# A change to a kernel

A Trainium2 kernel in Tile. Each change is traced through the code before it is run; then its result is given, and at the end why.

## The inputs

From the reference program:

~~~python
D_MODEL = 1024
BATCH = 1
SEQ = 512
DEPTH = 1
DEC_BATCH = 1
DEC_SEQ = 512
PAST_LEN = 128
A_HEADS = 8
A_HEAD_DIM = 64
A_WIDTH = A_HEADS * A_HEAD_DIM
DECAY_LORA = 64
ICLR_LORA = 64
GATE_LORA = 160
GN_EPS = 64e-5
B_HEADS = 8
Q_RANK = 256
KV_RANK = 128
QK_NOPE = 64
QK_ROPE = 32
V_DIM = 64
B_WIDTH = B_HEADS * V_DIM
ROPE_THETA = 10000.0
Q_BLOCK = 128
D_FF = ((8 * D_MODEL // 3 + 255) // 256) * 256
RMS_EPS = 1e-6
SHIFT_WIDTH = 3 * A_WIDTH + 2 * DECAY_LORA + 2 * ICLR_LORA + GATE_LORA
IN_SPLITS = (2 * D_MODEL, SHIFT_WIDTH, Q_RANK, KV_RANK, QK_ROPE)
N_IN = sum(IN_SPLITS)
A_SPLITS = (A_WIDTH, A_WIDTH, A_WIDTH, DECAY_LORA, DECAY_LORA, ICLR_LORA, ICLR_LORA, GATE_LORA)
kernel_name = "hybrid_rwkv7_mla_gated_encoder"
_drawn_inputs = setup_inputs
def setup_inputs(seed: int = 0) -> dict:
    key = jax.random.key(seed)
    ks = jax.random.split(key, 32)
    f32 = jnp.float32
    def nrm(k, shape, scale):
        return jax.random.normal(k, shape, f32) * scale
    return {
        "x_prompt": nrm(ks[0], (BATCH, SEQ, D_MODEL), 1.0),
        "x_sample": nrm(ks[1], (DEC_BATCH, DEC_SEQ, D_MODEL), 1.0),
        "norm_mix_g": 1.0 + nrm(ks[2], (DEPTH, D_MODEL), 0.02),
        "w_in": nrm(ks[3], (DEPTH, D_MODEL, N_IN), D_MODEL ** -0.5),
        "shift_mu": 0.3 + nrm(ks[4], (DEPTH, 2, SHIFT_WIDTH), 0.1),
        "decay_w2": nrm(ks[5], (DEPTH, 2, DECAY_LORA, A_WIDTH), 0.1 * DECAY_LORA ** -0.5),
        "decay_w0": nrm(ks[6], (DEPTH, 2, A_WIDTH), 1.0),
        "iclr_a2": nrm(ks[7], (DEPTH, 2, ICLR_LORA, A_WIDTH), 0.1 * ICLR_LORA ** -0.5),
        "iclr_a0": nrm(ks[8], (DEPTH, 2, A_WIDTH), 0.5),
        "gate_g2": nrm(ks[9], (DEPTH, GATE_LORA, A_WIDTH), GATE_LORA ** -0.5),
        "k_k": 0.85 + nrm(ks[10], (DEPTH, A_WIDTH), 0.05),
        "k_a": 1.0 + nrm(ks[11], (DEPTH, A_WIDTH), 0.05),
        "r_k": nrm(ks[12], (DEPTH, A_HEADS, A_HEAD_DIM), 0.1),
        "gn_g": 1.0 + nrm(ks[13], (DEPTH, A_WIDTH), 0.02),
        "gn_b": nrm(ks[14], (DEPTH, A_WIDTH), 0.02),
        "w_oa": nrm(ks[15], (DEPTH, A_WIDTH, D_MODEL), A_WIDTH ** -0.5),
        "q_norm_g": 1.0 + nrm(ks[16], (DEPTH, Q_RANK), 0.02),
        "w_uq": nrm(ks[17], (DEPTH, Q_RANK, B_HEADS * (QK_NOPE + QK_ROPE)), Q_RANK ** -0.5),
        "kv_norm_g": 1.0 + nrm(ks[18], (DEPTH, KV_RANK), 0.02),
        "w_ukv": nrm(ks[19], (DEPTH, KV_RANK, B_HEADS * (QK_NOPE + V_DIM)), KV_RANK ** -0.5),
        "w_ob": nrm(ks[20], (DEPTH, B_WIDTH, D_MODEL), B_WIDTH ** -0.5),
        "w_out": nrm(ks[21], (DEPTH, D_MODEL, D_MODEL), D_MODEL ** -0.5),
        "norm_ffn_g": 1.0 + nrm(ks[22], (DEPTH, D_MODEL), 0.02),
        "w_gu": nrm(ks[23], (DEPTH, D_MODEL, 2 * D_FF), D_MODEL ** -0.5),
        "w_down": nrm(ks[24], (DEPTH, D_FF, D_MODEL), D_FF ** -0.5),
        "final_norm_g": 1.0 + nrm(ks[25], (D_MODEL,), 0.02),
    }
def setup_inputs(seed=0):
    import zlib
    import numpy as np
    out = dict(_drawn_inputs(seed))
    spreads = {}
    factors = {'norm_mix_g': 4.338,
     'decay_w2': 8.0,
     'iclr_a2': 6.636,
     'k_k': 31.681,
     'gn_g': 119.031,
     'gn_b': 125.605,
     'q_norm_g': 8.0,
     'kv_norm_g': 8.0,
     'norm_ffn_g': 15.726,
     'final_norm_g': 22.095}
    for name, (base, spread) in spreads.items():
        noise = np.random.default_rng([zlib.crc32(name.encode()), seed]).standard_normal(out[name].shape)
        drawn = base * np.exp(spread * noise) if base else spread * noise
        out[name] = __import__('jax').numpy.asarray(drawn.astype(out[name].dtype))
    for name, factor in factors.items():
        out[name] = (out[name] * factor).astype(out[name].dtype)
    return out
~~~

## The kernel

This version passes the check below. Parts that the changes do not touch are left out, as marked.

~~~python
import math
from contextlib import ExitStack
import numpy as np
import concourse.bass as bass
import concourse.tile as tile
from concourse import mybir
from concourse._compat import with_exitstack
F32 = mybir.dt.float32
F32R = mybir.dt.float32r
AF = mybir.ActivationFunctionType
ALU = mybir.AluOpType
AX = mybir.AxisListType
PSUM = bass.MemoryType.PSUM
DRAM = bass.MemoryType.DRAM
P = 128
NB = 2
S = 512
D = 1024
KD = D // P
FF = 2816
NFF = FF // P
CH = 64
NCH = S // CH
NPAIR = 4
KAPPA = math.exp(-0.5)
RMS_EPS = 1e-6
GN_EPS = 64e-5
QSCALE = 96 ** -0.5
C_GMIX, C_GFFN, C_MU0, C_MU1, C_KK, C_KA, C_RK, C_GNG, C_GNB, C_W0, C_A0, C_QG, C_KVG = (
    0, 8, 16, 32, 48, 52, 56, 60, 64, 68, 76, 84, 86)
NCOL = 87
NF = 4
NST = 1
PSTAG = ("mg", 2)
ALAG = 2
NSTART = 27
L1, L2, L3 = 0.8, 0.7, 0.9
TL = 42
SLACK = 1.4
SLS = 1.4
PB = (4, 1)
PCE = lambda nc: nc.gpsimd
PRE = lambda nc: nc.vector
QLE = lambda nc: nc.vector
NT = 2
NBLK = 6
GD = 2
TCARGS = dict(schedule_with_timeline_sim=True)
LSPLIT = lambda nc: ((nc.gpsimd, 0, 16),)
T_W, T_A, T_G, T_X, T_R, T_K, T_V = 0, 1, 2, 3, 4, 8, 12
@with_exitstack
def trunk(ctx, tc, outs, x, w_in, w2, g2, w_uq, w_ukk, w_ukv, w_oab, w_out, w_gu, w_down,
# ... lines 53 to 55 left out
    def pool(stack, name, bufs=1, **kw):
        return stack.enter_context(tc.tile_pool(name=name, bufs=bufs, reuse_waits="tile", **kw))
    def ppool(stack, name, bufs=1):
        return stack.enter_context(tc.tile_pool(name=name, bufs=bufs, space=PSUM, reuse_waits="tile"))
    pe = {"cost": 0.0, "now": 0.0, "pin": False}
    def pin(ins, cost):
        if pe["pin"]:
            tc.keep_in_program_order(ins)
        pe["cost"] += cost
    def mm(out, lhsT, rhs, start=True, stop=True, **kw):
        n = math.prod(rhs.shape[1:]) * (1 if rhs.dtype == F32R else 4) / 2400
        pin(nc.tensor.matmul(out, lhsT, rhs, start=start, stop=stop, **kw), n if out.shape[0] > 64 else n / 2)
    def tr4(ps, src):
        for t in range(4):
            pin(nc.tensor.transpose(ps[:, t * P:(t + 1) * P], src(t), idn), P / 1200)
    def split(hi, lo, src, eng=None):
        nc.scalar.copy(hi, src)
        (eng or nc.vector).tensor_sub(lo, src, hi)
    def mm3(out, whi, wlo, xhi, xlo, start=True, stop=True, **kw):
        mm(out, whi, xhi, start=start, stop=False, **kw)
        yield 0
        mm(out, whi, xlo, start=False, stop=False, **kw)
        yield 0
        mm(out, wlo, xhi, start=False, stop=stop, **kw)
        yield 0
    const = pool(ctx, "const")
    dram = pool(ctx, "dram", space=DRAM)
    col = const.tile([P, NCOL], F32, name="col")
    nc.sync.dma_start(col, cols)
    idn = const.tile([P, P], F32, name="idn")
    nc.sync.dma_start(idn, ident)
    def cc(i, n=1, rows=slice(0, P)):
        return col[rows, i:i + n]
    c0 = const.tile([P, 16], F32, name="c0")
    half = const.tile([P, 16], F32, name="half")
    oka = const.tile([P, 4], F32, name="oka")
# ... lines 92 to 95 left out
    ones = const.tile([P, 1], F32, name="ones")
    nc.gpsimd.memset(ones, 1.0)
    mhalf = const.tile([P, 16], F32, name="mhalf")
    nc.gpsimd.memset(mhalf, -0.5)
    rwkv_in = [[dram.tile([P, 8, S], F32, name=f"rwkv_in{b}{p}") for p in range(NPAIR)] for b in range(NB)]
    gate_d = [[dram.tile([P, 2, S], F32, name=f"gate_d{b}{j}") for j in range(KD)] for b in range(NB)]
    o_d = [[dram.tile([P, S], F32, name=f"o_d{b}{p}") for p in range(NPAIR)] for b in range(NB)]
    y_d = [[dram.tile([P, S], F32, name=f"y_d{b}{p}") for p in range(NPAIR)] for b in range(NB)]
    def rstd_cols(dst, ss, n, scale, eps):
        nc.vector.tensor_scalar(dst, ss, scale, eps, op0=ALU.mult, op1=ALU.add)
        nc.gpsimd.tensor_tensor(dst, dst, mhalf[:, :n], op=ALU.pow)
    def row_stats(pp, sq, nh, name):
        ps = pp.tile([P, 512], F32, tag="mg", name=f"ss_{name}")
        sel = blk2sb if nh == 2 else ones
        for t in range(4):
            mm(ps[:, t * nh:(t + 1) * nh], sq[:, t * P:(t + 1) * P], sel)
        return ps[:, :4 * nh]
    def bcast_rows(sp, pp, rn, nh, name, rbtag):
        rb = sp.tile([P, S], F32, tag=rbtag[0], bufs=rbtag[1], name=f"rb_{name}")
        rb = rb.rearrange("p (t h c) -> p t h c", t=4, h=nh)
        nc.scalar.copy(rb, rn.rearrange("p (t h) -> p t h", t=4).unsqueeze(3).to_broadcast([P, 4, nh, P // nh]))
        ps = pp.tile([P, 512], F32, tag="mg", name=f"rbp_{name}")
        tr4(ps, lambda t: rb[:, t].rearrange("p h c -> p (h c)"))
        return ps
# ... lines 120 to 148 left out
    msk = cp.tile([P, P], F32, name="msk")
    nc.sync.dma_start(msk, mask2)
    rst = cp.tile([P, S], F32, name="rst")
    nc.sync.dma_start(rst, reset)
    b64 = cp.tile([P, P], F32, name="b64")
    nc.sync.dma_start(b64, blk64)
    blk2sb = cp.tile([P, 2], F32, name="blk2sb")
# ... lines 156 to 158 left out
    def pf(name):
        return psf.tile([P, S], F32, tag="f", bufs=NF, name=name)
    def mg(name):
        return psf.tile([P, S], F32, tag="mg", bufs=2, name=name)
    class _MG:
        def tile(self, shape, dt, tag=None, name=None):
            return mg(name)
    class _PS:
        def tile(self, shape, dt, tag=None, name=None):
            return psf.tile([P, S], F32, tag=PSTAG[0], bufs=PSTAG[1], name=name)
    class _PF:
        def tile(self, shape, dt, tag=None, name=None):
            return pf(name)
    e_d = [dram.tile([32, CH, CH], F32, name=f"e_d{i}") for i in range(2)]
    nt_d = [dram.tile([32, CH, CH], F32, name=f"nt_d{i}") for i in range(2)]
    bo_d = [[dram.tile([P, S], F32, name=f"bo_d{b}{p}") for p in range(NPAIR)] for b in range(NB)]
    mla_d = [dram.tile([P, 3, S], F32, name=f"mla_d{b}") for b in range(NB)]
    kr_d = [dram.tile([64, S], F32, name=f"kr_d{b}") for b in range(NB)]
# ... lines 177 to 180 left out
    h_hi = [hp.tile([P, KD, S], F32R, name=f"h_hi{b}") for b in range(NB)]
    h_lo = [hp.tile([P, KD, S], F32R, name=f"h_lo{b}") for b in range(NB)]
    wp = pool(hst, "w1", side="right")
    def norm_T(t, xt, sp, newps, gcol, hi, lo, name):
        ss = sp.tile([P, 1], F32, tag="nss", bufs=4, name=f"nss_{name}{t}")
        ht = sp.tile([P, D], F32, tag="nh", bufs=2, name=f"nh_{name}{t}")
# ... lines 187 to 189 left out
        ts = slice(t * P, (t + 1) * P)
        for g in range(2):
# ... lines 192 to 194 left out
            sc = sp.tile([P, 4, P], F32, tag="nsc", bufs=2, name=f"nsc_{name}{t}{g}")
# ... lines 196 to 199 left out
    def proj(ti, name):
        res = [pf(f"pj_{name}{b}") for b in range(NB)]
        wt = []
        for q in range(2):
            raw = wp.tile([P, 4 * P], F32, tag="wraw", bufs=2, name=f"wraw_{name}{q}")
            nc.sync.dma_start(raw, w_in[ti][:, q * 512:(q + 1) * 512])
            hi = wp.tile([P, 4 * P], F32R, tag="whi", bufs=2, name=f"whi_{name}{q}")
            lo = wp.tile([P, 4 * P], F32R, tag="wlo", bufs=2, name=f"wlo_{name}{q}")
# ... lines 208 to 216 left out
    def sh(name):
        return wp.tile([P, S], F32, tag="sh", bufs=2, name=name)
    def shifted(out, ps, ti, rows=slice(0, P)):
        nc.scalar.activation(out[rows], ps[rows], AF.Copy, scale=c0[rows, ti:ti + 1])
        nc.vector.scalar_tensor_tensor(out=out[rows, 1:S], in0=ps[rows, 0:S - 1], scalar=cc(C_MU0 + ti, 1, rows),
                                       in1=out[rows, 1:S], op0=ALU.mult, op1=ALU.add)
        nc.vector.scalar_tensor_tensor(out=out[rows, 0:S - 1], in0=ps[rows, 1:S], scalar=cc(C_MU1 + ti, 1, rows),
                                       in1=out[rows, 0:S - 1], op0=ALU.mult, op1=ALU.add)
    def rkv_tiles(p):
        for i, ti in enumerate((T_R, T_K, T_V)):
            for b, ps in enumerate((yield from proj(7 + 3 * p + i, f"rkv{p}{i}"))):
                t = sh(f"shr{p}{i}{b}")
                shifted(t, ps, ti + p)
                nc.sync.dma_start(rwkv_in[b][p][:, i], t)
    def gate_tile(j, e):
        for b, ps in enumerate((yield from proj(19 + 2 * j + e, f"gt{j}{e}"))):
            t = sh(f"gtt{j}{e}{b}")
            nc.scalar.activation(t, ps, AF.Tanh, scale=0.5)
            nc.sync.dma_start(gate_d[b][j][:, e], t)
    def mla_tiles():
        for i in range(3):
            for b, ps in enumerate((yield from proj(i, f"mla{i}"))):
                t = sh(f"mla{i}{b}")
                nc.scalar.copy(t, ps)
                nc.sync.dma_start(mla_d[b][:, i], t)
    with ExitStack() as s0:
        xp = pool(s0, "xp")
        xts = []
        for b in range(NB):
            xt = []
            for t in range(4):
                xtile = xp.tile([P, D], F32, tag="x", bufs=8, name=f"x{b}{t}")
# ... lines 249 to 254 left out
    def lora_phase():
        with ExitStack() as sl:
            lp = pool(sl, "lora")
            lw = [[lp.tile([P, S], F32R, name=f"lw{b}{i}") for i in range(2)] for b in range(NB)]
            la = [[lp.tile([P, S], F32R, name=f"la{b}{i}") for i in range(2)] for b in range(NB)]
            lg = [[lp.tile([P, S], F32R, name=f"lg{b}{i}") for i in range(2)] for b in range(NB)]
            lx = [[lp.tile([P, S], F32R, name=f"lx{b}{i}") for i in range(2)] for b in range(NB)]
            tosb = lp.tile([64, S], F32, name="tosb")
# ... lines 263 to 292 left out
            w2hi = lp.tile([P, 4, S], F32R, name="w2hi")
            w2lo = lp.tile([P, 4, S], F32R, name="w2lo")
            g2hi = lp.tile([P, 2, S], F32R, name="g2hi")
            g2lo = lp.tile([P, 2, S], F32R, name="g2lo")
            for i in range(4):
                t = lp.tile([P, S], F32, tag="raw", bufs=2, name=f"w2raw{i}")
                nc.sync.dma_start(t, w2[i])
                split(w2hi[:, i], w2lo[:, i], t)
            for i in range(2):
                t = lp.tile([P, S], F32, tag="raw", bufs=2, name=f"g2raw{i}")
                nc.sync.dma_start(t, g2[i])
                split(g2hi[:, i], g2lo[:, i], t)
            for p in range(NPAIR):
                for b in range(NB):
                    sl_p = slice(p * P, (p + 1) * P)
                    for i in range(4):
# ... lines 309 to 311 left out
                        t = lp.tile([P, S], F32, tag="lut", bufs=4, name=f"lut{b}{p}{i}")
# ... lines 313 to 321 left out
                    t = lp.tile([P, S], F32, tag="lut", bufs=4, name=f"lugt{b}{p}")
# ... lines 323 to 327 left out
    def attn_norms(ap, b):
        def nsq(nm):
            return ap.tile([P, S], F32, tag="nsq", bufs=1, name=nm)
        def normed(i0, n, gcol, dsts, nm):
            pq = ap.tile([P, n, S], F32, tag="pq", name=f"pq{nm}")
            nc.sync.dma_start(pq, mla_d[b][:, i0:i0 + n])
            rn = ap.tile([P, 8], F32, tag="rn", bufs=2, name=f"rn{nm}")
            for i in range(n):
                sq = nsq(f"sq{nm}{i}")
                nc.scalar.activation(sq, pq[:, i], AF.Square)
                yield 10 if i == 0 else 1.5
                ps = pf(f"ss_{nm}{i}")
                for t in range(4):
                    mm(ps[:, t:t + 1], sq[:, t * P:(t + 1) * P], ones)
                nc.scalar.copy(rn[:, i * 4:i * 4 + 4], ps[:, :4])
            if n == 2:
                nc.vector.tensor_add(rn[:, :4], rn[:, :4], rn[:, 4:])
            rstd_cols(rn[:, :4], rn[:, :4], 4, 1.0 / (n * P), RMS_EPS)
            yield 4
            rb = bcast_rows(ap, _PF(), rn[:, :4], 1, nm, ("qf", 1))
            for i in range(n):
                t = nsq(f"nf{nm}{i}")
                nc.vector.scalar_tensor_tensor(out=t, in0=pq[:, i], scalar=cc(gcol + i), in1=rb,
                                               op0=ALU.mult, op1=ALU.mult)
                split(*dsts[i], t)
            yield 1
        qn = [[ap.tile([P, S], F32R, tag=f"qn{i}{j}", name=f"qn{b}{i}{j}") for j in range(2)] for i in range(2)]
        yield from normed(0, 2, C_QG, qn, f"q{b}")
        kvn = [ap.tile([P, S], F32R, tag=f"kvn{j}", name=f"kvn{b}{j}") for j in range(2)]
        yield from normed(2, 1, C_KVG, [kvn], f"k{b}")
        return qn, kvn
    def attn_v(ap, b, kvn):
        wv = ap.tile([P, S], F32, tag="pr", bufs=ALAG + 1, name=f"wv{b}")
        nc.sync.dma_start(wv, w_ukv)
        wvh = ap.tile([P, S], F32R, tag="qh", bufs=2, name=f"wvh{b}")
        wvl = ap.tile([P, S], F32R, tag="ql", bufs=2, name=f"wvl{b}")
        split(wvh, wvl, wv)
        vt = ap.tile([P, 4, S], F32, tag="vt", name=f"vt{b}")
# ... lines 366 to 371 left out
        kr = ap.tile([64, S], F32, tag="pr", bufs=ALAG + 1, name=f"kr{b}")
        nc.sync.dma_start(kr, kr_d[b])
        kt = [[ap.tile([P, S], F32R, tag=f"kt{e}{j}", name=f"kt{b}{e}{j}") for j in range(2)] for e in range(2)]
# ... lines 375 to 379 left out
    def attn_k(ap, b, p, kvn):
        wk = ap.tile([P, P], F32, tag="wk", bufs=2, name=f"wk{b}{p}")
        nc.sync.dma_start(wk, w_ukk[p])
        wkh = ap.tile([P, P], F32R, tag="wkh", bufs=2, name=f"wkh{b}{p}")
        wkl = ap.tile([P, P], F32R, tag="wkl", bufs=2, name=f"wkl{b}{p}")
        split(wkh, wkl, wk)
        ps = pf(f"kps{b}{p}")
        yield from mm3(ps, wkh, wkl, kvn[0], kvn[1])
        return ps
    def attn_kt(kt, ps):
        for e in range(2):
            rows = slice(0, 64) if e == 0 else slice(64, 128)
            nc.scalar.copy(kt[e][0][rows], ps[rows])
            nc.vector.tensor_sub(kt[e][1][rows], ps[rows], kt[e][0][rows])
    def attn_q(ap, b, hd, qn, tab):
        wq = ap.tile([P, 2 * P], F32, tag="wq", bufs=2, name=f"wq{b}{hd}")
        nc.sync.dma_start(wq, w_uq[hd])
        wqh = ap.tile([P, 2 * P], F32R, tag="wqh", bufs=2, name=f"wqh{b}{hd}")
        wql = ap.tile([P, 2 * P], F32R, tag="wql", bufs=2, name=f"wql{b}{hd}")
        split(wqh, wql, wq, QLE(nc))
        ps = pf(f"qps{b}{hd}")
# ... lines 401 to 403 left out
        qf = ap.tile([P, S], F32, tag="qf", bufs=1, name=f"qf{b}{hd}")
        nc.vector.tensor_mul(qf, ps, tab[hd % 2])
        qh = ap.tile([P, S], F32R, tag="qh", bufs=2, name=f"qh{b}{hd}")
        ql = ap.tile([P, S], F32R, tag="ql", bufs=2, name=f"ql{b}{hd}")
        split(qh, ql, qf, QLE(nc))
        return qh, ql, pe["now"] + pe["cost"] + 2.6
    def attention(ap, tab):
        pending = []
        def finish():
# ... lines 413 to 428 left out
            ob = ap.tile([P, S], F32, tag="pr", bufs=ALAG + 1, name=f"ob{b}{p}")
# ... lines 430 to 432 left out
        for b in range(NB):
# ... lines 434 to 438 left out
            for hd in range(8):
                qh, ql, at = q
                e = hd % 2
                if e == 0:
                    pT = [ap.tile([P, 4, S], F32, tag="pT", bufs=2, name=f"pT{b}{hd + i}") for i in range(2)]
                for qb in range(4):
# ... lines 445 to 448 left out
                    mx = ap.tile([P, 4], F32, tag="mx", bufs=4, name=f"mx{b}{hd}{qb}")
                    nc.vector.reduce_max(mx[:, 0:1], sc, axis=AX.X)
                    nc.vector.tensor_scalar_mul(mx[:, 1:2], mx[:, 0:1], -QSCALE)
                    pr = ap.tile([P, S], F32, tag="pr", bufs=ALAG + 1, name=f"pr{b}{hd}{qb}")
# ... lines 453 to 477 left out
    zf = rp.tile([P, S], F32, tag="tmp", bufs=NT, name="zf")
    nc.gpsimd.memset(zf, 0.0)
    zr = rp.tile([P, P], mybir.dt.bfloat16, tag="zr", name="zr")
# ... lines 481 to 484 left out
    NI = 2
    HA, HB = slice(0, 64), slice(64, 128)
    Q = [slice(i * 32, i * 32 + 32) for i in range(4)]
    def tr_halves(name, src, dsts):
        ps = mg(name)
        tr4(ps, lambda t: src[:, t * P:(t + 1) * P])
        for dst, h in dsts:
            d2 = dst.rearrange("p (t o) k -> p o t k", o=2)
            for o in range(2):
                nc.scalar.copy(d2[:, o], ps[o * 64:(o + 1) * 64].rearrange("p (t c) -> p t c", t=4)[:, :, h * 64:(h + 1) * 64])
    class Unit:
        count = 0
        def __init__(self, b, p):
            self.b, self.p, self.nm = b, p, f"{b}{p}"
            self.par = Unit.count % 2
            Unit.count += 1
        def tmp(self, name):
            return rp.tile([P, S], F32, tag="tmp", bufs=NT, name=f"{name}{self.nm}")
        def prep(self, free):
            b, p, nm, tmp = self.b, self.p, self.nm, self.tmp
            kra, krb, arb, bka, bkb = [], [], [], [], []
            x3 = rp.tile([P, 3, S], F32, tag="rkv", bufs=1, name=f"rkv{nm}")
# ... lines 507 to 515 left out
            rn = rp.tile([P, 8], F32, tag="rn", bufs=2, name=f"rn{nm}")
# ... lines 517 to 520 left out
            nkk = rp.tile([P, S], F32, tag="nkk", bufs=1, name=f"nkk{nm}")
# ... lines 522 to 530 left out
            for d in range(NI):
                def rev(t):
                    return t[:, ::-1] if d else t
                c_ = tmp(f"c{d}")
                nc.sync.dma_start(c_, rwkv_in[b][p][:, 3 + d])
                a_ = rp.tile([P, S], F32, tag="a", bufs=1, name=f"a{nm}{d}")
                nc.sync.dma_start(a_, rwkv_in[b][p][:, 5 + d])
                nc.vector.tensor_tensor_scan(c_, rst, c_, 0.0, op0=ALU.mult, op1=ALU.add)
                pp_ = rp.tile([P, NCH, CH + 1], F32, tag="pp", bufs=2, name=f"pp{nm}{d}")
# ... lines 540 to 542 left out
                bt_ = rp.tile([P, S], F32, tag="bt", bufs=2, name=f"bt{nm}{d}")
                nc.vector.scalar_tensor_tensor(out=bt_, in0=rev(nkk), scalar=-1.0, in1=a_, op0=ALU.mult, op1=ALU.mult)
                nc.vector.tensor_mul(bt_, bt_, c_)
                kt_ = rp.tile([P, S], F32, tag="kt", bufs=2, name=f"kt{nm}{d}")
# ... lines 547 to 551 left out
            sva = rp.tile([P, NI, NCH, CH], F32, tag="sva", bufs=2, name=f"sva{nm}")
            svb = rp.tile([P, NI, NCH, CH], F32, tag="svb", bufs=2, name=f"svb{nm}")
            pc = rp.tile([P, NI, NCH], F32, tag="pc", bufs=2, name=f"pc{nm}")
# ... lines 555 to 557 left out
            for d, (rev, pp_, bt_, kt_) in enumerate(halves):
                ka_ = rp.tile([P, NCH, P], F32, tag="kra", bufs=4, name=f"kra{nm}{d}")
                kb_ = rp.tile([P, NCH, P], F32, tag="krb", bufs=4, name=f"krb{nm}{d}")
# ... lines 561 to 565 left out
                nt_ = rp.tile([P, NCH, CH], F32, tag="nt", bufs=1, name=f"nt{nm}{d}")
                rb_ = rp.tile([P, NCH, CH], F32, tag="arb", bufs=4, name=f"arb{nm}{d}")
# ... lines 568 to 584 left out
            for d, (rev, pp_, bt_, kt_) in enumerate(halves):
# ... lines 586 to 597 left out
                ba_ = rp.tile([P, NCH, CH], F32, tag="bka", bufs=4, name=f"bka{nm}{d}")
                bb_ = rp.tile([P, NCH, CH], F32, tag="bkb", bufs=4, name=f"bkb{nm}{d}")
# ... lines 600 to 616 left out
        def lanes(self):
            nm = self.nm
            nt, ed = nt_d[self.par], e_d[self.par]
            lane = rp.tile([P, 32, 32], F32, tag="lane", bufs=1, name=f"lane{nm}")
# ... lines 621 to 625 left out
            for eng, m0, m1 in LSPLIT(nc):
                el = rp.tile([P, m1 - m0, 32], F32, tag=f"el{m0}", bufs=1, name=f"el{nm}{m0}")
# ... lines 628 to 632 left out
            for s in range(31):
                n = 31 - s
                for eng, m0, m1, el in els:
# ... lines 636 to 638 left out
                    lt = rp.tile([P, 144], F32, tag=f"lt{m0}", bufs=1, name=f"lt{nm}{s}{m0}")
# ... lines 640 to 651 left out
        def merge(self):
# ... lines 653 to 655 left out
            for i in range(NI):
                e_ = rp.tile([P, NCH, CH], F32, tag="e", bufs=4, name=f"e{nm}{i}")
                def tmp3(name):
                    return rp.tile([P, NCH, 32], F32, tag=name, bufs=1, name=f"{name}{nm}{i}")
# ... lines 660 to 681 left out
        def state(self):
            nm, sva, svb, pc, ee = self.nm, self.sva, self.svb, self.pc, self.ee
            kra, krb, arb, bka, bkb = self.kra, self.krb, self.arb, self.bka, self.bkb
            op = psf.tile([P, S], F32, tag="o", bufs=1, name=f"o{nm}")
# ... lines 686 to 688 left out
            for c in range(NCH):
                s1 = psf.tile([P, NI, CH], F32, tag="st", bufs=NST, name=f"s1{nm}{c}")
# ... lines 691 to 693 left out
                rs_ = rp.tile([P, NI, CH], F32, tag="rs", bufs=3, name=f"rs{nm}{c}")
                nc.vector.tensor_copy(rs_, s1)
                def oslice(i):
                    cn = c if i == 0 else NCH - 1 - c
                    return slice(cn * CH, (cn + 1) * CH)
                def orev(i, t):
                    return t if i == 0 else t[:, ::-1]
# ... lines 701 to 707 left out
                if not last:
                    sp_ = rp.tile([P, NI, CH], F32, tag="rs", bufs=3, name=f"sp{nm}{c}")
# ... lines 710 to 712 left out
                s2 = psf.tile([P, NI, CH], F32, tag="st", bufs=NST, name=f"s2{nm}{c}")
# ... lines 714 to 719 left out
                if not last:
                    s3 = psf.tile([P, NI, CH], F32, tag="st", bufs=NST, name=f"s3{nm}{c}")
# ... lines 722 to 732 left out
        def post(self):
            b, p, nm = self.b, self.p, self.nm
            def tmp(name):
                return rp.tile([P, S], F32, tag="pt", bufs=1, name=f"{name}{nm}")
            os_ = rp.tile([P, S], F32, tag="os", bufs=1, name=f"os{nm}")
            nc.scalar.copy(os_, self.op)
            yield 1
            mp = psf.tile([P, S], F32, tag=PSTAG[0], bufs=PSTAG[1], name=f"mp{nm}")
# ... lines 741 to 747 left out
            rn = rp.tile([P, 8], F32, tag="rnp", bufs=2, name=f"gnr{nm}")
# ... lines 749 to 755 left out
    NU = len(units)
    def has(*k):
        return lambda: k in done
    def state_thread():
        for i in range(NU):
            yield has("merge", i)
            yield has("prep", i)
            yield 1
            yield from units[i].state()
            done.add(("state", i))
    def post_thread():
        for i in range(NU):
            yield has("state", i)
            yield from units[i].post()
            done.add(("post", i))
    def prep_thread():
        for i, (_, p) in enumerate(order):
            yield has("rkv", p)
            yield from units[i].prep(has("state", i - 2) if i > 1 else 0)
            done.add(("prep", i))
    def merge_thread():
        for i in range(NU):
            yield has("lanes", units[i].nm)
            yield "at", solved[units[i].nm]
            yield from units[i].merge()
            done.add(("merge", i))
    def fill_thread():
# ... lines 783 to 785 left out
        yield from mla_tiles()
        for j in range(KD):
            for e in range(2):
                yield from gate_tile(j, e)
        hst.close()
        with ExitStack() as sa:
            ap = pool(sa, "attn", side="right")
            tab = []
            for e, src in enumerate((te, to)):
                t = ap.tile([P, S], F32, name=f"tab{e}")
                nc.sync.dma_start(t, src)
                tab.append(t)
            yield from attention(ap, tab)
        mtiles(sw, 1, side="right")
        wop.append(pool(sw, "wo", side="right"))
        wq.append(wo_quarter(0, 0))
    def combine(b, cp_, newps, m):
        yo = [[cp_.tile([P, NPAIR, S], F32R, name=f"yo{b}{e}{j}") for j in range(2)] for e in range(2)]
        for e in (1, 0):
            for p in range(NPAIR):
                t = cp_.tile([P, S], F32, tag="ld", bufs=2, name=f"ld{b}{e}{p}")
                nc.sync.dma_start(t, (y_d, o_d)[e][b][p])
                if e == 0:
                    bg = cp_.tile([P, 2, S], F32, tag="g3", bufs=2, name=f"bg{b}{p}")
                    nc.sync.dma_start(bg[:, 0], bo_d[b][p])
                    nc.sync.dma_start(bg[:, 1], rwkv_in[b][p][:, 7])
                    nc.gpsimd.tensor_add(t, t, bg[:, 0])
                    nc.vector.tensor_mul(t, t, bg[:, 1])
                split(yo[e][0][:, p], yo[e][1][:, p], t)
        yield 8
        for j in range(KD):
            g_ = cp_.tile([P, 2, S], F32, tag="g3", bufs=2, name=f"g3{j}{b}")
            nc.sync.dma_start(g_, gate_d[b][j])
            for e in (1, 0):
                raw = cp_.tile([P, 4 * P], F32, tag="raw", bufs=2, name=f"wab{b}{j}{e}")
                nc.sync.dma_start(raw, w_oab[j][:, e * 512:(e + 1) * 512])
                wt = [cp_.tile([P, 4 * P], F32R, tag=f"w{i}", bufs=2, name=f"wab{b}{j}{e}{i}") for i in range(2)]
                split(*wt, raw)
                ps = newps(f"pab{j}{b}{e}")
                for k in range(NPAIR):
                    ws = slice(k * P, (k + 1) * P)
                    yield from mm3(ps, wt[0][:, ws], wt[1][:, ws], yo[e][0][:, k], yo[e][1][:, k],
                                   start=(k == 0), stop=(k == NPAIR - 1))
                nc.vector.scalar_tensor_tensor(out=g_[:, e], in0=g_[:, e], scalar=1.0, in1=ps,
                                               op0=ALU.add, op1=ALU.mult)
            nc.gpsimd.tensor_add(g_[:, 0], g_[:, 0], g_[:, 1])
            nc.scalar.activation(m[0][:, j], g_[:, 0], AF.Copy, scale=0.5)
            nc.vector.scalar_tensor_tensor(out=m[1][:, j], in0=g_[:, 0], scalar=0.5, in1=m[0][:, j],
                                           op0=ALU.mult, op1=ALU.subtract)
    p4 = ctx.enter_context(ExitStack())
    x2 = []
    mt = [None, None]
    m0st = ExitStack()
    def mtiles(st, b, **kw):
        mp_ = pool(st, f"m{b}", **kw)
        mt[b] = [mp_.tile([P, KD, S], F32R, name=f"m{b}{j}") for j in range(2)]
    sw = ExitStack()
    wop, wq = [], []
    def wo_quarter(b, q):
        hi = wop[0].tile([P, KD, 256], F32R, tag="woh", bufs=2, name=f"woh{b}{q}")
        lo = wop[0].tile([P, KD, 256], F32R, tag="wol", bufs=2, name=f"wol{b}{q}")
        for k2 in range(KD // 2):
            ks = slice(k2 * 2, k2 * 2 + 2)
            raw = wop[0].tile([P, 2, 256], F32, tag="raw", bufs=2, name=f"wor{b}{q}{k2}")
            nc.sync.dma_start(raw, w_out[ks, :, q * 256:(q + 1) * 256].rearrange("k p c -> p k c"))
            split(hi[:, ks], lo[:, ks], raw)
        return hi, lo
    def combine_thread():
        for i in range(NU):
            yield has("post", i)
        yield has("attn", 0)
        rst_.close()
        x2p = pool(p4, "x2p")
        x2.extend(x2p.tile([P, D], F32, name=f"x2_{t}") for t in range(8))
        for t in range(8):
            nc.sync.dma_start(x2[t], x[t // 4, (t % 4) * P:(t % 4 + 1) * P, :])
        mtiles(m0st, 0)
        with ExitStack() as s3:
            yield from combine(0, pool(s3, "c30"), mg, mt[0])
    done.add(("rkv", 0))
    drive([(200000, state_thread()), (150000, post_thread()), (120000, merge_thread()),
           (100000, prep_thread()), (0, fill_thread()), (0, combine_thread())])
    front.close()
    ps4 = ppool(p4, "ps4")
    BANKS = ("b0", "b1", "b2", "b3")
    rot = [0]
    def dn(name):
        rot[0] += 1
        return ps4.tile([P, 512], F32, tag=BANKS[rot[0] % 4], bufs=2, name=name)
    def run(gen):
        for _ in gen:
            pass
    def mm3x(*a, **kw):
        run(mm3(*a, **kw))
    def project(b, qs=range(4)):
        for q in qs:
            wh, wl = wq.pop() if wq else wo_quarter(b, q)
            for t in range(4):
                ts = slice(t * P, (t + 1) * P)
                ps = dn(f"pwo{b}{t}{q}")[:, 0:256]
                for k in range(KD):
                    mm3x(ps, mt[b][0][:, k, ts], mt[b][1][:, k, ts], wh[:, k], wl[:, k],
                         start=(k == 0), stop=(k == KD - 1))
                xv = x2[b * 4 + t][:, q * 256:(q + 1) * 256]
                nc.vector.tensor_add(xv, xv, ps)
    project(0)
    m0st.close()
    with ExitStack() as s3:
        run(combine(1, pool(s3, "c31", side="right"), dn, mt[1]))
        wq.append(wo_quarter(1, 0))
    KH = KD // 2
    def operand(pl, name):
        return [pl.tile([P, KH, S], F32R, name=f"{name}{i}") for i in range(2)]
    b1p = pool(p4, "b1p")
    B11, B21 = operand(b1p, "B11"), operand(b1p, "B21")
    fw = pool(p4, "fw")
    nst = ExitStack()
    np_ = pool(nst, "np4")
    def normed(b, t):
        xt, name = x2[b * 4 + t], f"{b}{t}"
        ss = np_.tile([P, 1], F32, tag="nss", bufs=4, name=f"nssf{name}")
        ht = np_.tile([P, D], F32, tag="nh", bufs=1, name=f"nhf{name}")
        nc.scalar.activation(ht, xt, AF.Square, accum_out=ss)
        rstd_cols(ss, ss, 1, 1.0 / D, RMS_EPS)
        nc.vector.tensor_scalar_mul(ht, xt, ss)
        res = []
        for g in range(2):
            ps = dn(f"nt_f{name}{g}")
            tr4(ps, lambda i: ht[:, (g * 4 + i) * P:(g * 4 + i + 1) * P])
            sc = np_.tile([P, KH, P], F32, tag="nsc", bufs=4, name=f"nscf{name}{g}")
            nc.vector.tensor_mul(sc, ps.rearrange("p (k t) -> p k t", k=KH),
                                 cc(C_GFFN + g * KH, KH).unsqueeze(2).to_broadcast([P, KH, P]))
            res.append(sc)
        return res
    def first_norm(t):
        ts = slice(t * P, (t + 1) * P)
        for dst, sc in zip((B11, B21), normed(0, t)):
            split(dst[0][:, :, ts], dst[1][:, :, ts], sc, nc.gpsimd)
    def second_norm(t):
        ts = slice(t * P, (t + 1) * P)
        b12, b22 = normed(1, t)
        b11h, b11l, b21h, b21l = (o[i][:, :, ts] for o in (B11, B21) for i in range(2))
        t_ = np_.tile([P, KH, P], F32, tag="nt", bufs=2, name=f"ntf{t}")
        def out(dst, src, eng):
            split(dst[0][:, :, ts], dst[1][:, :, ts], src, eng)
        out(B22, b22, nc.gpsimd)
        nc.vector.tensor_sub(t_, b12, b11h)
        nc.vector.tensor_sub(t_, t_, b11l)
        out(T1, t_, nc.gpsimd)
        nc.gpsimd.tensor_sub(b12, b22, b12)
        out(T3, b12, nc.vector)
        nc.vector.tensor_sub(t_, b22, t_)
        out(T2, t_, nc.vector)
        nc.gpsimd.tensor_sub(t_, b21h, t_)
        nc.gpsimd.tensor_add(t_, t_, b21l)
        out(T4, t_, nc.vector)
    def fw_raw(src, name):
        raw = fw.tile([P, D], F32, tag="raw", bufs=3, name=name)
        nc.sync.dma_start(raw, src)
        return raw
    def block(src, name):
        hi = fw.tile([P, 512], F32R, tag="bhi", bufs=NBLK, name=f"{name}h")
        lo = fw.tile([P, 512], F32R, tag="blo", bufs=NBLK, name=f"{name}l")
        split(hi, lo, src)
        return hi, lo
    def a_blocks(j):
        g, u = fw_raw(w_gu[j, 0], f"graw{j}"), fw_raw(w_gu[j, 1], f"uraw{j}")
        a11, a12, a21, a22 = g[:, :512], g[:, 512:], u[:, :512], u[:, 512:]
        def tmp(i):
            return fw.tile([P, 512], F32, tag="s", bufs=3, name=f"s{i}_{j}")
        yield block(a11, f"a11_{j}")
        s1, s2 = tmp(1), tmp(2)
        nc.gpsimd.tensor_add(s1, a21, a22)
        nc.gpsimd.tensor_sub(s2, s1, a11)
        yield block(s1, f"S1_{j}")
        yield block(s2, f"S2_{j}")
        yield block(a12, f"a12_{j}")
        s4 = tmp(4)
        nc.gpsimd.tensor_sub(s4, a12, s2)
        yield block(s4, f"S4_{j}")
        s3 = tmp(3)
        nc.gpsimd.tensor_sub(s3, a11, a21)
        yield block(s3, f"S3_{j}")
        yield block(a22, f"a22_{j}")
    a_d = [dram.tile([P, NB, S], F32, name=f"a_d{j}") for j in range(NFF)]
    def prod(ps, wt, op_, first):
        for k in range(KH):
            mm3x(ps, wt[0][:, k * P:(k + 1) * P], wt[1][:, k * P:(k + 1) * P], op_[0][:, k], op_[1][:, k],
                 start=(first and k == 0), stop=False, skip_group_check=True)
    ev = {}
    def bank(i, name):
        return ps4.tile([P, S], F32, tag=BANKS[i], bufs=2, name=name)
    def gate_up(j):
        blk = a_blocks(j)
        c11 = bank(0, f"pgA{j}")
        prod(c11, next(blk), B11, True)
        p1 = ev["p"].tile([P, S], F32, tag="p1", bufs=2, name=f"p1_{j}")
        nc.scalar.copy(p1, c11)
        yield
        y = bank(1, f"pgB{j}")
        prod(y, next(blk), T1, True)
        p5 = ev["p"].tile([P, S], F32, tag="p5", bufs=2, name=f"p5_{j}")
        nc.scalar.copy(p5, y)
        nc.gpsimd.tensor_add(p5, p5, p1)
        yield
        a = ev["p"].tile([P, NB, S], F32, tag="a", bufs=2, name=f"a{j}")
        x_ = bank(2, f"pgC{j}")
        prod(x_, next(blk), T2, True)
        nc.vector.tensor_add(a[:, 1], x_, p1)
        yield
        prod(c11, next(blk), B21, False)
        nc.scalar.activation(a[:, 0], c11, AF.Silu)
        yield
        prod(y, next(blk), B22, False)
        nc.vector.tensor_add(a[:, 1], a[:, 1], y)
        nc.scalar.activation(a[:, 1], a[:, 1], AF.Silu)
        yield
        prod(x_, next(blk), T3, False)
        nc.vector.tensor_add(p5, p5, x_)
        nc.vector.tensor_mul(a[:, 1], a[:, 1], p5)
        wt = next(blk)
        yield
        prod(x_, wt, T4, False)
        nc.vector.tensor_add(p1, p1, x_)
        nc.vector.tensor_mul(a[:, 0], a[:, 0], p1)
        nc.sync.dma_start(a_d[j], a)
    project(1, range(2))
    for t in range(4):
        first_norm(t)
    project(1, range(2, 4))
    sw.close()
    tp_ = ctx.enter_context(ExitStack())
    tpp = pool(tp_, "tpp", side="right")
    B22, T1, T2, T3, T4 = (operand(tpp, n) for n in ("B22", "T1", "T2", "T3", "T4"))
    for t in range(4):
        second_norm(t)
    nst.close()
    evst = ExitStack()
    ev["p"] = pool(evst, "evp")
    st = [gate_up(j) for j in range(NFF)]
    for j in range(NFF):
        for i in range(7):
            next(st[j], None)
            if j and i == 1:
                next(st[j - 1], None)
    next(st[-1], None)
    tp_.close()
    fp = pool(p4, "fp", side="right")
    groups = [[0]] + [list(range(g, min(g + GD, NFF))) for g in range(1, NFF, GD)]
    fg = fin = None
    for gi, grp in enumerate(groups):
        acts, wds = [], []
        for j in grp:
            pieces = []
            for nm, src in (("a", a_d[j].rearrange("p b s -> p (b s)")), ("d", w_down[j])):
                if gi == 0:
                    raw = fw_raw(src, f"{nm}raw{j}")
                    pieces.append([block(raw[:, i * 512:(i + 1) * 512], f"{nm}{j}{i}") for i in range(2)])
                else:
                    raw = fp.tile([P, D], F32, tag="raw", bufs=3, name=f"{nm}raw{j}")
                    nc.sync.dma_start(raw, src)
                    hi = fp.tile([P, 2, 512], F32R, tag=f"{nm}hi", bufs=4, name=f"{nm}hi{j}")
                    lo = fp.tile([P, 2, 512], F32R, tag=f"{nm}lo", bufs=4, name=f"{nm}lo{j}")
                    r2 = raw.rearrange("p (i c) -> p i c", i=2)
                    split(hi, lo, r2)
                    pieces.append([(hi[:, i], lo[:, i]) for i in range(2)])
            acts.append(pieces[0]), wds.append(pieces[1])
        if gi == 1:
            evst.close()
            fin = pool(p4, "fin")
            fg = fin.tile([P, D], F32, name="fg")
            nc.sync.dma_start(fg, fng)
        lastg = gi == len(groups) - 1
        for tt in range(8):
            b, t = tt // 4, tt % 4
            ts = slice(t * P, (t + 1) * P)
            for hf in range(2):
                ps = dn(f"pdn{gi}{tt}{hf}")
                for n in range(len(grp)):
                    mm3x(ps, acts[n][b][0][:, ts], acts[n][b][1][:, ts], *wds[n][hf],
                         start=(n == 0), stop=(n == len(grp) - 1))
                xv = x2[tt][:, hf * 512:(hf + 1) * 512]
                nc.vector.tensor_add(xv, xv, ps)
            if lastg:
                ss = fin.tile([P, 1], F32, tag="fss", bufs=2, name=f"fss{tt}")
                junk = fin.tile([P, D], F32, tag="fj", bufs=1, name=f"fj{tt}")
                nc.scalar.activation(junk, x2[tt], AF.Square, accum_out=ss)
                rstd_cols(ss, ss, 1, 1.0 / D, RMS_EPS)
                nc.vector.scalar_tensor_tensor(out=x2[tt], in0=x2[tt], scalar=ss, in1=fg, op0=ALU.mult, op1=ALU.mult)
                nc.sync.dma_start((out_p, out_s)[b][t * P:(t + 1) * P, :], x2[tt])
def layout(i):
    f = np.float32
# ... lines 1078 to 1081 left out
    A = 2048
    kr = 4384 + np.arange(32)
    rot = np.concatenate([kr[16:], kr[:16]])
    cols = [4000 + np.arange(128), 4128 + np.arange(128), 4256 + np.arange(128), None,
            3584 + np.arange(128), 3712 + np.arange(128), 3840 + np.arange(128)]
    for p in range(4):
        for o in (0, 512, 1024):
            cols.append(A + o + p * 128 + np.arange(128))
    for j in range(8):
        cols.append(j * 128 + np.arange(128))
        cols.append(1024 + j * 128 + np.arange(128))
    wt = np.zeros((len(cols), P, KD, P), f)
    for t, c in enumerate(cols):
        if c is None:
            c = np.concatenate([kr, rot, 3968 + np.arange(32)])
        wt[t, :, :, :len(c)] = w[:, c].reshape(KD, P, len(c)).transpose(1, 0, 2)
# ... lines 1098 to 1122 left out
    def put(c, v):
        v = v.reshape(-1, P).T
        cl[:, c:c + v.shape[1]] = v
# ... lines 1126 to 1169 left out
def kernel(**inputs):
# ... lines 1171 to 1174 left out
    for k, v in layout(inputs).items():
        arrays[f"in_{k}"] = v
        args[k] = nc.dram_tensor(f"in_{k}", v.shape, mybir.dt.from_np(v.dtype), kind="ExternalInput").ap()
    outs = [nc.dram_tensor(f"out_{i}", (S, D), F32, kind="ExternalOutput").ap() for i in range(NB)]
# ... lines 1179 to 1183 left out
~~~

## The check

Each version is built for the chip and then run in the instruction-level simulator with its race detector on. The run must end, and the outputs must be finite and agree with the reference within bounds. A version can fail by a data race, a semaphore race, a deadlock, NaN or inf, wrong values, a read of memory that it has not written, or a refusal by the build. The simulator fills memory that was never written with NaN and refuses most reads of bytes that still belong to an earlier tile. Tile gives a tile its slot at its first write; tiles of one tag take their slots in the order in which the code first writes them, while other ready work may be reordered; a deadlock over slots is found when the kernel is built. The race detector takes semaphore waits and drains, with what follows from them, as order. Queue order serves between TensorE's matmuls and transposes, except in the row-tile case below; on another engine it does not order a compute instruction's write after an earlier compute instruction's read, whatever the distance. It also counts as data races, when nothing orders them, two engines on one PSUM bank and 32-partition quadrant, reads included; two matmuls from different row tiles of one tiling mode into one bank and quadrant; and two Pool instructions in which different Q7 cores both read or both write the same 16 partitions, the cores being counted from each operand's start partition. A wait on an engine's compute instruction covers its earlier compute instructions. Most reads of SBUF or PSUM bytes last written under another tensor's name are refused, padding included.

## Change 1, to the kernel above

~~~diff
--- before.py
+++ after.py
@@ -43,8 +43,7 @@
 PRE = lambda nc: nc.vector
 QLE = lambda nc: nc.vector
 NT = 2
-NBLK = 6
-GD = 2
+NBLK = 5
 TCARGS = dict(schedule_with_timeline_sim=True)
 LSPLIT = lambda nc: ((nc.gpsimd, 0, 16),)
 T_W, T_A, T_G, T_X, T_R, T_K, T_V = 0, 1, 2, 3, 4, 8, 12
@@ -796,6 +795,7 @@
                 nc.sync.dma_start(t, src)
                 tab.append(t)
             yield from attention(ap, tab)
+        fwr.append(pool(ctx, "fwr", side="right"))
         mtiles(sw, 1, side="right")
         wop.append(pool(sw, "wo", side="right"))
         wq.append(wo_quarter(0, 0))
@@ -840,7 +840,7 @@
         mp_ = pool(st, f"m{b}", **kw)
         mt[b] = [mp_.tile([P, KD, S], F32R, name=f"m{b}{j}") for j in range(2)]
     sw = ExitStack()
-    wop, wq = [], []
+    wop, wq, fwr = [], [], []
     def wo_quarter(b, q):
         hi = wop[0].tile([P, KD, 256], F32R, tag="woh", bufs=2, name=f"woh{b}{q}")
         lo = wop[0].tile([P, KD, 256], F32R, tag="wol", bufs=2, name=f"wol{b}{q}")
@@ -877,18 +877,17 @@
             pass
     def mm3x(*a, **kw):
         run(mm3(*a, **kw))
-    def project(b, qs=range(4)):
-        for q in qs:
-            wh, wl = wq.pop() if wq else wo_quarter(b, q)
-            for t in range(4):
-                ts = slice(t * P, (t + 1) * P)
-                ps = dn(f"pwo{b}{t}{q}")[:, 0:256]
-                for k in range(KD):
-                    mm3x(ps, mt[b][0][:, k, ts], mt[b][1][:, k, ts], wh[:, k], wl[:, k],
-                         start=(k == 0), stop=(k == KD - 1))
-                xv = x2[b * 4 + t][:, q * 256:(q + 1) * 256]
-                nc.vector.tensor_add(xv, xv, ps)
-    project(0)
+    def project(b, q, ws, ts_=range(4)):
+        for t in ts_:
+            ts = slice(t * P, (t + 1) * P)
+            ps = dn(f"pwo{b}{t}{q}")[:, 0:256]
+            for k in range(KD):
+                mm3x(ps, mt[b][0][:, k, ts], mt[b][1][:, k, ts], ws[0][:, k], ws[1][:, k],
+                     start=(k == 0), stop=(k == KD - 1))
+            xv = x2[b * 4 + t][:, q * 256:(q + 1) * 256]
+            nc.vector.tensor_add(xv, xv, ps)
+    for q in range(4):
+        project(0, q, wq.pop() if wq else wo_quarter(0, q))
     m0st.close()
     with ExitStack() as s3:
         run(combine(1, pool(s3, "c31", side="right"), dn, mt[1]))
@@ -896,9 +895,8 @@
     KH = KD // 2
     def operand(pl, name):
         return [pl.tile([P, KH, S], F32R, name=f"{name}{i}") for i in range(2)]
-    b1p = pool(p4, "b1p")
-    B11, B21 = operand(b1p, "B11"), operand(b1p, "B21")
-    fw = pool(p4, "fw")
+    bp_ = pool(p4, "bp")
+    B11, B21, B22, T1 = (operand(bp_, n) for n in ("B11", "B21", "B22", "T1"))
     nst = ExitStack()
     np_ = pool(nst, "np4")
     def normed(b, t):
@@ -912,7 +910,7 @@
         for g in range(2):
             ps = dn(f"nt_f{name}{g}")
             tr4(ps, lambda i: ht[:, (g * 4 + i) * P:(g * 4 + i + 1) * P])
-            sc = np_.tile([P, KH, P], F32, tag="nsc", bufs=4, name=f"nscf{name}{g}")
+            sc = np_.tile([P, KH, P], F32, tag=f"nsc{g}", bufs=(4, 2)[g], name=f"nscf{name}{g}")
             nc.vector.tensor_mul(sc, ps.rearrange("p (k t) -> p k t", k=KH),
                                  cc(C_GFFN + g * KH, KH).unsqueeze(2).to_broadcast([P, KH, P]))
             res.append(sc)
@@ -921,26 +919,30 @@
         ts = slice(t * P, (t + 1) * P)
         for dst, sc in zip((B11, B21), normed(0, t)):
             split(dst[0][:, :, ts], dst[1][:, :, ts], sc, nc.gpsimd)
+    def combo(dst, t, src, eng):
+        ts = slice(t * P, (t + 1) * P)
+        split(dst[0][:, :, ts], dst[1][:, :, ts], src, eng)
     def second_norm(t):
         ts = slice(t * P, (t + 1) * P)
         b12, b22 = normed(1, t)
-        b11h, b11l, b21h, b21l = (o[i][:, :, ts] for o in (B11, B21) for i in range(2))
-        t_ = np_.tile([P, KH, P], F32, tag="nt", bufs=2, name=f"ntf{t}")
-        def out(dst, src, eng):
-            split(dst[0][:, :, ts], dst[1][:, :, ts], src, eng)
-        out(B22, b22, nc.gpsimd)
-        nc.vector.tensor_sub(t_, b12, b11h)
-        nc.vector.tensor_sub(t_, t_, b11l)
-        out(T1, t_, nc.gpsimd)
+        combo(B22, t, b22, nc.gpsimd)
+        t1 = np_.tile([P, KH, P], F32, tag="nt", bufs=2, name=f"ntf{t}")
+        nc.vector.tensor_sub(t1, b12, B11[0][:, :, ts])
+        nc.vector.tensor_sub(t1, t1, B11[1][:, :, ts])
+        combo(T1, t, t1, nc.gpsimd)
         nc.gpsimd.tensor_sub(b12, b22, b12)
-        out(T3, b12, nc.vector)
-        nc.vector.tensor_sub(t_, b22, t_)
-        out(T2, t_, nc.vector)
-        nc.gpsimd.tensor_sub(t_, b21h, t_)
-        nc.gpsimd.tensor_add(t_, t_, b21l)
-        out(T4, t_, nc.vector)
+        return b12
+    def other_combos(t, t3):
+        ts = slice(t * P, (t + 1) * P)
+        combo(T3, t, t3, nc.vector)
+        nc.vector.tensor_add(t3, t3, B11[0][:, :, ts])
+        nc.vector.tensor_add(t3, t3, B11[1][:, :, ts])
+        combo(T2, t, t3, nc.vector)
+        nc.gpsimd.tensor_sub(t3, B21[0][:, :, ts], t3)
+        nc.gpsimd.tensor_add(t3, t3, B21[1][:, :, ts])
+        combo(T4, t, t3, nc.gpsimd)
     def fw_raw(src, name):
-        raw = fw.tile([P, D], F32, tag="raw", bufs=3, name=name)
+        raw = fwr[0].tile([P, D], F32, tag="raw", bufs=3, name=name)
         nc.sync.dma_start(raw, src)
         return raw
     def block(src, name):
@@ -957,9 +959,12 @@
         s1, s2 = tmp(1), tmp(2)
         nc.gpsimd.tensor_add(s1, a21, a22)
         nc.gpsimd.tensor_sub(s2, s1, a11)
+        if j < 2:
+            yield block(a12, f"a12_{j}")
         yield block(s1, f"S1_{j}")
         yield block(s2, f"S2_{j}")
-        yield block(a12, f"a12_{j}")
+        if j > 1:
+            yield block(a12, f"a12_{j}")
         s4 = tmp(4)
         nc.gpsimd.tensor_sub(s4, a12, s2)
         yield block(s4, f"S4_{j}")
@@ -982,23 +987,31 @@
         p1 = ev["p"].tile([P, S], F32, tag="p1", bufs=2, name=f"p1_{j}")
         nc.scalar.copy(p1, c11)
         yield
+        def left():
+            prod(c11, next(blk), B21, False)
+            a = ev["p"].tile([P, NB, S], F32, tag="a", bufs=2, name=f"a{j}")
+            nc.scalar.activation(a[:, 0], c11, AF.Silu)
+            return a
+        if j < 2:
+            a = left()
+            yield
         y = bank(1, f"pgB{j}")
         prod(y, next(blk), T1, True)
         p5 = ev["p"].tile([P, S], F32, tag="p5", bufs=2, name=f"p5_{j}")
         nc.scalar.copy(p5, y)
+        yield
+        x_ = bank(2, f"pgC{j}")
+        prod(x_, next(blk), T2, True)
+        e1 = ev["p"].tile([P, S], F32, tag="e1", bufs=1, name=f"e1_{j}")
+        nc.vector.tensor_add(e1, x_, p1)
         nc.gpsimd.tensor_add(p5, p5, p1)
         yield
-        a = ev["p"].tile([P, NB, S], F32, tag="a", bufs=2, name=f"a{j}")
-        x_ = bank(2, f"pgC{j}")
-        prod(x_, next(blk), T2, True)
-        nc.vector.tensor_add(a[:, 1], x_, p1)
-        yield
-        prod(c11, next(blk), B21, False)
-        nc.scalar.activation(a[:, 0], c11, AF.Silu)
-        yield
+        if j > 1:
+            a = left()
+            yield
         prod(y, next(blk), B22, False)
-        nc.vector.tensor_add(a[:, 1], a[:, 1], y)
-        nc.scalar.activation(a[:, 1], a[:, 1], AF.Silu)
+        nc.vector.tensor_add(e1, e1, y)
+        nc.scalar.activation(a[:, 1], e1, AF.Silu)
         yield
         prod(x_, next(blk), T3, False)
         nc.vector.tensor_add(p5, p5, x_)
@@ -1009,29 +1022,49 @@
         nc.vector.tensor_add(p1, p1, x_)
         nc.vector.tensor_mul(a[:, 0], a[:, 0], p1)
         nc.sync.dma_start(a_d[j], a)
-    project(1, range(2))
+    wo1 = [wq.pop() if wq else wo_quarter(1, 0), wo_quarter(1, 1)]
+    for q in range(2):
+        for t in range(4):
+            project(1, q, wo1[q], [t])
+            if t % 2:
+                first_norm(q * 2 + t // 2)
+    wo1 = [wo_quarter(1, q) for q in (2, 3)]
+    t3 = []
     for t in range(4):
-        first_norm(t)
-    project(1, range(2, 4))
+        for q in (2, 3):
+            project(1, q, wo1[q - 2], [t])
+        if t:
+            t3.append(second_norm(t - 1))
     sw.close()
+    fw = pool(ctx, "fw", side="right")
     tp_ = ctx.enter_context(ExitStack())
     tpp = pool(tp_, "tpp", side="right")
-    B22, T1, T2, T3, T4 = (operand(tpp, n) for n in ("B22", "T1", "T2", "T3", "T4"))
-    for t in range(4):
-        second_norm(t)
-    nst.close()
+    T2, T3, T4 = (operand(tpp, n) for n in ("T2", "T3", "T4"))
+    for t in range(3):
+        other_combos(t, t3[t])
+    st = [gate_up(j) for j in range(NFF)]
     evst = ExitStack()
-    ev["p"] = pool(evst, "evp")
-    st = [gate_up(j) for j in range(NFF)]
+    class _EV:
+        def tile(self, *a, **kw):
+            if "q" not in ev:
+                nst.close()
+                ev["q"] = pool(evst, "evp")
+            return ev["q"].tile(*a, **kw)
+    ev["p"] = _EV()
+    t3.append(second_norm(3))
+    other_combos(3, t3[3])
+    for i in range(2):
+        for j in range(2):
+            next(st[j])
     for j in range(NFF):
-        for i in range(7):
+        for i in range(2 if j < 2 else 0, 7):
             next(st[j], None)
-            if j and i == 1:
+            if j and i == 2:
                 next(st[j - 1], None)
     next(st[-1], None)
     tp_.close()
     fp = pool(p4, "fp", side="right")
-    groups = [[0]] + [list(range(g, min(g + GD, NFF))) for g in range(1, NFF, GD)]
+    groups = [[0]] + [[g, g + 1] for g in range(1, NFF - 3, 2)] + [[NFF - 3, NFF - 2, NFF - 1]]
     fg = fin = None
     for gi, grp in enumerate(groups):
         acts, wds = [], []
~~~

### Trace

1. The diff, hunk by hunk.
- Constants: `NBLK` 6 to 5 (tags `bhi`, `blo`); `GD` is removed.
- `fill_thread`: pool `fwr` opens on the right after attention, before `m1` and `wo`. `fwr` joins the list line.
- `project(b, q, ws, ts_)`: one quarter per call, weights handed in; PSUM still through `dn`.
- Pools: `b1p` becomes `bp` with B11, B21, B22, T1; the left-side `fw` is gone from here.
- `normed`: `nsc` becomes `nsc0` (4 slots) and `nsc1` (2 slots).
- `combo`, `second_norm`, `other_combos`: T2, T3, T4 come later, from the kept `b12` tile.
- `fw_raw` draws from `fwr[0]`.
- `a_blocks`, `gate_up`: for j < 2 the a12 block and the B21 product come second; new tag `e1`.
- Main sequence: norms interleaved with `project`; `fw` and `tpp` on the right; lazy `_EV` pool; last group of three.

2. Names and order. Is `fwr[0]` filled before use? `fill_thread` appends it during `drive`, and the first `fw_raw` comes from `next(st[0])`, after `drive`. T2, T3 and T4 are bound before `other_combos(0, t3[0])`. `GD` is used nowhere else, since `groups` was rewritten. The list is [0], then [1,2] through [17,18], because range(1, 19, 2) ends at 17, then [19,20,21]: 22 tiles, each once.

3. `second_norm` algebra. Previously `t_` was T1 = b12 − B11 and T2 = b22 − T1. Now t3 = b22 − b12, and adding B11 hi and lo gives b22 − b12 + B11, the same T2. T4 = B21 − T2 as before. All operands are SBUF tiles from partition 0, so Pool touches no PSUM here. Values agree.

4. `nsc0` slots. The first norms write four `nsc0` tiles, each read by `split`. The second norms write four more and keep them in `t3` until `other_combos`. Four slots hold four kept tiles, and the earlier four are released by their splits into B11, which wait for nothing later. `nsc1` with two slots: b22 is last read by `nc.gpsimd.tensor_sub(b12, b22, b12)` in its own call. No tile waits on a later one.

5. Block order against product order. For j = 0 the blocks come as a11, a12, S1, S2, S4, S3, a22. The products are B11, B21 (`left()`), T1, T2, B22, T3, T4. Each pairing matches the previous one: a12 with B21, S1 with T1, S2 with T2. For j = 2 the order is a11, S1, S2, a12, as before. In C11, `left()` still follows the `p1` copy, so p1 holds only a11·B11.

6. PSUM. The c11, y and x_ banks use tags `b0`, `b1`, `b2`, two slots each. In the start-up, j = 0 and j = 1 each hold one `b0` slot after two steps. The remaining calls for j = 0 take `b1` and `b2`; trip j = 1 takes the second slots; trip j = 2 takes a third `b0` tile, whose predecessor was last read by j = 0's Silu, traced earlier. j = 0's final `prod(x_, wt, T4, False)` comes at i == 2 of trip j = 1, before j = 2's x_. Nothing is caught here.

7. Slots of `p1`, `a` and `raw`. `a_blocks` loads graw and uraw. With j = 0 and j = 1 both open after two steps, four raw tiles share three slots. The fourth, uraw1, needs graw0's release. graw0's readers include s3_0 = a11 − a21, emitted when j = 0 yields S3, after uraw1 is traced. Is that a cycle? s3_0 depends on graw0 and uraw0, not on uraw1. The block tiles in front of it need attention: before uraw1's first readers (s1_1), j = 1 writes only a11_1 and a12_1, both from graw1. So bhi's order is a11_0, a11_1, a12_0, a12_1, S1_0, S2_0, and so on.

8. Correcting that order against the loop: `for i in range(2): for j in range(2)` does interleave so, and by the end `next(blk)` has run s1_1 and s2_1 on Pool, since they precede `yield block(a12)` for j < 2. Tag `s` therefore gets s1_0, s2_0, s1_1, s2_1 in three slots. s2_1 waits for s1_0's release, by the S1_0 split, which needs a fifth block slot and no s tile. The S1_0 split is traced after s2_1 on ScalarE and VectorE, while s2_1 is on Pool. However, s1_1 reads uraw1, which takes graw0's slot, and graw0's last reader, s3_0, needs an s slot after s2_1. s2_1 needs s1_1 written, hence uraw1 loaded, hence s3_0, which is first written after s2_1 in tag order. This is a real suspicion of a slot cycle: uraw1 → s3_0 → s2_1 → s1_1 → uraw1. The Trainium skill does not say that tiles of one tag take their slots in the order of their first writes; under the stated rule for tags it closes into a deadlock, found when scheduling runs.

9. Space, at peaks before the FFN ends. At `tpp`, with np_ open: x2 32 KiB, bp 64, np about 20, fwr 12, fw 26, tpp 48, plus about 1 for const and about 3 for `msk`, `rst`, `b64` and `blk2sb`: about 206 KiB, under the roughly 208 KiB the Trainium skill's SBUF page leaves after the descriptor scratch. `evp` (18) replaces np_ (20).

10. Space when `fp` opens. `tp_.close()` frees tpp, but which line frees bp? None: `bp_ = pool(p4, "bp")` lives in `p4`, as do x2p and later fin and fp; fw and fwr live in `ctx`. In bytes per partition:
- x2: 8 × 4096 = 32768.
- bp: 4 operands × 2 × (4 × 512 × 4 = 8192) = 65536.
- fwr: 3 × 4096 = 12288.
- fw: 5 × 2048 twice, plus 3 × 2048 = 26624.
- fp: raw 3 × 4096 = 12288, and `ahi`, `alo`, `dhi`, `dlo` each 4 × 4096 = 65536; together 77824.

The sum is 215040, already above about 208 KiB, without const (col 348, idn 512 and more). `evp` is still open when group 1 writes its fp tiles: p1 4096, p5 4096, a 8192, e1 2048 = 18432, giving 233472, above even the full 224 KiB = 229376. After `evst.close()`, fin (fg and fj, 8192) still leaves 223232.

11. The same sum on the passing code: x2 32768, b1p 32768, fw 12288 + 24576 + 6144 = 43008, evp 16384, fp 77824: 202752 plus const, which fits. The difference is the 32 KiB for B22 and T1, moved from the closed `tpp` into the never-closed `bp`, plus `e1`, less one block pair.

12. Remaining places. At exit, `ctx` unwinds `fw` before `p4`'s `fp`, although fp lies above it on the right; the printed lines do not show whether that is checked. The rwkv-stage total cannot be formed, as parts of prep, merge and post are left out.

13. Weighing. The space overrun holds on every schedule and is met when the pools are laid out, ahead of any scheduling cycle from step 8. The forecast is a build refusal for lack of SBUF around `fp`; the slot cycle ranks second.

Verdict before the run: the build refuses it (chance of passing: 6 in 100).

### Result

The version was refused by the build.

~~~text
ValueError: Not enough space for pool "fp" with 76 kb per partition, max_allocated=0 in MemoryType.SB. There was 51.71875 kb per partition left
  Pool allocated at kernel.py:56
  line 1213, in kernel: trunk(tc, outs, **args)
~~~

## Trying a fix

Step 10 found it: `fp` needs the message's 76 kb while `bp` (64) and `evp` (18) are still open, leaving 51.71875. Both are dead after the last `gate_up`, so both can close first. Step 8's cycle through `uraw1` and `s3_0` would come next and is also mended.

~~~diff
--- before.py
+++ after.py
@@ -896,5 +896,6 @@
     def operand(pl, name):
         return [pl.tile([P, KH, S], F32R, name=f"{name}{i}") for i in range(2)]
-    bp_ = pool(p4, "bp")
+    bst = ExitStack()
+    bp_ = pool(bst, "bp")
     B11, B21, B22, T1 = (operand(bp_, n) for n in ("B11", "B21", "B22", "T1"))
     nst = ExitStack()
@@ -957,9 +958,9 @@
             return fw.tile([P, 512], F32, tag="s", bufs=3, name=f"s{i}_{j}")
         yield block(a11, f"a11_{j}")
+        if j < 2:
+            yield block(a12, f"a12_{j}")
         s1, s2 = tmp(1), tmp(2)
         nc.gpsimd.tensor_add(s1, a21, a22)
         nc.gpsimd.tensor_sub(s2, s1, a11)
-        if j < 2:
-            yield block(a12, f"a12_{j}")
         yield block(s1, f"S1_{j}")
         yield block(s2, f"S2_{j}")
@@ -1064,5 +1065,7 @@
     next(st[-1], None)
     tp_.close()
-    fp = pool(p4, "fp", side="right")
+    evst.close()
+    bst.close()
+    fp = pool(ctx, "fp", side="right")
     groups = [[0]] + [[g, g + 1] for g in range(1, NFF - 3, 2)] + [[NFF - 3, NFF - 2, NFF - 1]]
     fg = fin = None
@@ -1085,5 +1088,4 @@
             acts.append(pieces[0]), wds.append(pieces[1])
         if gi == 1:
-            evst.close()
             fin = pool(p4, "fin")
             fg = fin.tile([P, D], F32, name="fg")
~~~

Closing `evp` and `bp` returns 82 kb, so `fp` fits, and 8 kb of `fin` after it. With `fp` in `ctx`, the right side unwinds in reverse order. With `a12` yielded before the sums, all `s` tiles of j = 0 precede `s1_1`, so `graw0` can be released for `uraw1`. Risks are the tight stage with `tpp` and `np_`, about 206 kb, and a slot cycle or numeric fault in left-out lines. Chance of passing: 77 in 100.

The patched version passed the check.

The run confirms that the patched version builds and passes the simulator check; it was not run on a chip. The patch cures the fault. It keeps the change, giving up only `fp` opening beside `evp`: group 1's loads may now wait for bytes of `bp` or `evp`. A fourth `raw` slot's 4 KiB would not fit: by the message's figure, less than 2 KiB is left while `tpp` (48) and `np_` (20) are both open. "would come next" is not shown: neither the `a_blocks` hunk nor the move of `fp` to `ctx` was tested alone.

## Why change 1 failed

A pool must fit beside every pool still open, as the message shows. Before the change, `tp_.close()` freed B22 and T1 ahead of `fp`, and `b1p` held only B11 and B21. That left room even with `evp` open until group 1. Closing `evp` alone would now leave 69.71875 KiB, still too little, so `bp` has to close as well.

On a chip. The build refuses this version, so no program exists and nothing reaches a chip.

The trace in hindsight. Step 10 decided it; its sums hold, and so does step 11's.

Step 6 is false: "comes at i == 2 of trip j = 1". `gate_up` yields six times for each j, so j = 0's seventh call, at i == 6 of its own trip, runs the last `prod`.

Step 7 is false: "writes only a11_1 and a12_1" before s1_1. Only a11_1 comes earlier; step 8 corrects it.

Step 8's slot cycle follows from the printed slot rule, but no run reached it. The patched version lacks it: s1 and s2 now follow the a12 block, so all of j = 0's `s` tiles, s3_0 included, come before s1_1.

Step 12's unwinding doubt stays open: the patched version puts `fp` in `ctx`, so it closes before `fw`, and no run tested the other order alone.

To carry over. When tiles move from a pool that is closed early into a longer-lived one, add up every pool still open at each later pool opening, and check which line closes the new home.
